# A change to a kernel

A Trainium2 kernel in raw Bass. Each change is traced through the code before it is run; then its result is given, and at the end why.

## The inputs

From the reference program:

~~~python
D_MODEL = 1024
BATCH = 1
SEQ = 256
DEPTH = 2
RMS_EPS = 1e-6
L2_EPS = 1e-6
NEG_INF = -1e30
DN_HEADS = 4
DN_HEAD_DIM = 128
DN_WIDTH = DN_HEADS * DN_HEAD_DIM
DN_CONV = 4
DN_CHUNK = 64
SC_GROUPS = 4
SC_WIDTH = SC_GROUPS * 128
SC_CONV = 3
SWA_Q_HEADS = 16
SWA_KV_HEADS = 2
SWA_HEAD_DIM = 64
SWA_WINDOW = 128
SWA_BLOCK = 128
FFN_DIM = 3584
N_EXPERTS = 8
TOP_K = 2
EXPERT_DIM = 3584
EVEN_IN_SIZES = (DN_WIDTH, DN_WIDTH, DN_WIDTH,
                 DN_WIDTH,
                 DN_HEADS, DN_HEADS,
                 SC_WIDTH, SC_WIDTH, SC_WIDTH)
EVEN_IN = sum(EVEN_IN_SIZES)
EVEN_MIX = DN_WIDTH + SC_WIDTH
ODD_IN_SIZES = (SWA_Q_HEADS * SWA_HEAD_DIM, SWA_KV_HEADS * SWA_HEAD_DIM, SWA_KV_HEADS * SWA_HEAD_DIM)
ODD_IN = sum(ODD_IN_SIZES)
ODD_MIX = SWA_Q_HEADS * SWA_HEAD_DIM
kernel_name = "hybrid_deltanet_shortconv_swa_moe"
_drawn_inputs = setup_inputs
def setup_inputs(seed: int = 0) -> dict:
    key = jax.random.key(seed)
    ks = iter(jax.random.split(key, 32))
    f32 = jnp.float32
    ne = (DEPTH + 1) // 2
    no = DEPTH // 2
    def dense(shape, fan_in):
        return jax.random.normal(next(ks), shape, f32) * (fan_in ** -0.5)
    def gain(shape):
        return 1.0 + 0.05 * jax.random.normal(next(ks), shape, f32)
    x = jax.random.normal(next(ks), (BATCH, SEQ, D_MODEL), f32)
    a_init = jax.random.uniform(next(ks), (ne, DN_HEADS), f32, 1.0, 16.0)
    dt = jnp.exp(jax.random.uniform(next(ks), (ne, DN_HEADS), f32,
                                    float(np.log(1e-3)), float(np.log(1e-1))))
    return {
        "x": x,
        "ev_norm1": gain((ne, D_MODEL)),
        "ev_w_in": dense((ne, D_MODEL, EVEN_IN), D_MODEL),
        "ev_conv_qkv": dense((ne, DN_CONV, 3 * DN_WIDTH), DN_CONV),
        "ev_a_log": jnp.log(a_init),
        "ev_dt_bias": dt + jnp.log(-jnp.expm1(-dt)),
        "ev_o_norm": gain((ne, DN_HEAD_DIM)),
        "ev_conv_sc": dense((ne, SC_CONV, SC_WIDTH), SC_CONV),
        "ev_w_out": dense((ne, EVEN_MIX, D_MODEL), EVEN_MIX),
        "ev_norm2": gain((ne, D_MODEL)),
        "ev_ffn_w1": dense((ne, D_MODEL, FFN_DIM), D_MODEL),
        "ev_ffn_w3": dense((ne, D_MODEL, FFN_DIM), D_MODEL),
        "ev_ffn_w2": dense((ne, FFN_DIM, D_MODEL), FFN_DIM),
        "od_norm1": gain((no, D_MODEL)),
        "od_w_in": dense((no, D_MODEL, ODD_IN), D_MODEL),
        "od_q_norm": gain((no, SWA_HEAD_DIM)),
        "od_k_norm": gain((no, SWA_HEAD_DIM)),
        "od_sinks": 0.5 * jax.random.normal(next(ks), (no, SWA_Q_HEADS), f32),
        "od_w_out": dense((no, ODD_MIX, D_MODEL), ODD_MIX),
        "od_norm2": gain((no, D_MODEL)),
        "od_router": dense((no, D_MODEL, N_EXPERTS), D_MODEL),
        "od_moe_w1": dense((no, N_EXPERTS, D_MODEL, EXPERT_DIM), D_MODEL),
        "od_moe_w3": dense((no, N_EXPERTS, D_MODEL, EXPERT_DIM), D_MODEL),
        "od_moe_w2": dense((no, N_EXPERTS, EXPERT_DIM, D_MODEL), EXPERT_DIM),
    }
def setup_inputs(seed=0):
    import zlib
    import numpy as np
    out = dict(_drawn_inputs(seed))
    spreads = {}
    factors = {'od_q_norm': 2.837, 'od_k_norm': 2.747, 'od_sinks': 16.594}
    for name, (base, spread) in spreads.items():
        noise = np.random.default_rng([zlib.crc32(name.encode()), seed]).standard_normal(out[name].shape)
        drawn = base * np.exp(spread * noise) if base else spread * noise
        out[name] = __import__('jax').numpy.asarray(drawn.astype(out[name].dtype))
    for name, factor in factors.items():
        out[name] = (out[name] * factor).astype(out[name].dtype)
    return out
~~~

## The kernel

This version passes the check below. Parts that the changes do not touch are left out, as marked.

~~~python
from contextlib import ExitStack
import numpy as np
import concourse.bass as bass
from concourse import mybir
F32 = mybir.dt.float32
F32R = mybir.dt.float32r
I32 = mybir.dt.int32
ALU = mybir.AluOpType
ACT = mybir.ActivationFunctionType
AX = mybir.AxisListType
P = 128
D = 1024
T = 256
TT = T // P
KD = D // P
H = 4
GW = 512
F = 3584
NF = F // GW
FC = GW // P
NE = 8
CAP = P
QH, KVH, HD = 16, 2, 64
GRP = QH // KVH
UNIT = KD * GW
HALF = UNIT // 2
NS = 3
EPS = 1e-6
NEG = -1e30
LEVELS = 7
U_Q, U_K, U_V, U_CG, U_XIN, U_BG, U_Z, U_OUT0, U_FFN = 0, 1, 2, 3, 4, 5, 6, 7, 9
U_IN1 = U_FFN + 3 * NF
U_OUT1 = U_IN1 + 3
U_ROUTER = U_OUT1 + 2
U_MOE = U_ROUTER + 1
U_PASS = 3 * NF * NE
EVEN_COL = {U_Q: 0, U_K: 512, U_V: 1024, U_Z: 1536, U_BG: 2056, U_CG: 2568, U_XIN: 3080}
C_ID, C_UI, C_US, C_ONE, C_IOTA, C_MAIN = 0, 128, 256, 384, 512, 640
C_LEV = C_MAIN
C_MASK = C_LEV + LEVELS * P
C_ALL = C_MASK + 2 * P
ARENA = 10304
# ... lines 43 to 57 left out
def band(t, k, n):
    return t[:, 0:k * n].rearrange("p (k n) -> p k n", k=k)
def build_program(nc, a, out):
    with ExitStack() as ctx:
        def sb(name, shape, dt=F32):
            return ctx.enter_context(nc.sbuf_tensor(name, shape, dt))
        def sem(names):
            return [ctx.enter_context(nc.semaphore(n)) for n in names.split()]
        raw = [sb(f"raw{s}", [P, UNIT]) for s in range(NS)]
        whi = [sb(f"whi{s}", [P, UNIT], F32R) for s in range(NS)]
        wlo = [sb(f"wlo{s}", [P, UNIT], F32R) for s in range(NS)]
        xres = sb("xres", [P, TT, D])
        hThi = sb("hThi", [P, KD, T], F32R)
# ... lines 71 to 73 left out
        PT = sb("PT", [P, TT, P], F32R)
# ... lines 75 to 78 left out
        ident, upper, strict, ones, iota = (cst[:, c:c + P] for c in (C_ID, C_UI, C_US, C_ONE, C_IOTA))
        def view(t, at, *shape):
            v = t[:, at:at + int(np.prod(shape))]
            if len(shape) == 1:
                return v
            names = "abcd"[:len(shape)]
            return v.rearrange(f"p ({' '.join(names)}) -> p {' '.join(names)}",
                               **{k: s for k, s in zip(names[1:], shape[1:])})
        def ar(at, *shape):
            return view(arena, at, *shape)
        def sm(at, *shape):
            return view(small, at, *shape)
        def over_heads(x, n=H):
            return x.unsqueeze(1).to_broadcast([P, n, x.shape[1]])
        def along(x, n):
            return x.unsqueeze(2).to_broadcast([P, x.shape[1], n])
        xn = ar(0, TT, D)
        gain = ar(2048, D)
        Q, K, V = ar(0, H, T), ar(1024, H, T), ar(2048, H, T)
        conv_in = [ar(3072 + H * (3 + T) * n, H, 3 + T) for n in range(3)]
        sq = [ar(6180, H, T), ar(3072, H, T)]
        KN = ar(3072, 2, H, P)
# ... lines 101 to 106 left out
        osq = ar(8228, 2, GW)
        S1 = ar(1024, H, P)
        wT = ar(1536, H, P)
        lev = xres[:, 0, 0:LEVELS * P].rearrange("p (n i) -> p n i", i=P)
        rowbuf = [xres[:, 1, n * GW:(n + 1) * GW].rearrange("p (h i) -> p h i", h=H) for n in range(2)]
        Tm, Bm = (ar(8228, H, P), ar(2048, H, P)), (ar(8740, H, P), ar(2560, H, P))
        Aoff, M1 = (ar(9252, H, P), ar(5120, H, P)), (ar(9764, H, P), rowbuf[0])
        eG = ar(5632, H, P)
        rr = sm(320, 2, TT, H)
        bk, so, so2, om, orr = (sm(336 + 8 * n, TT, H) for n in range(5))
        qkv = ar(0, TT, D + 2 * KVH * HD)
        qT = ar(2560, KD, T)
        kdup = ar(4608, TT, KVH, 2, HD)
        kT = ar(5120, KVH, T)
        masks = ar(5632, 2, P)
        hsq = ar(5888, TT, QH + KVH, HD)
        prob = [ar(5888 + 1024 * n, 1024) for n in range(2)]
        probT = [ar(7936 + 1024 * n, 8, P) for n in range(2)]
        sil = ar(2048, TT, GW)
        actf = ar(3072, TT, GW)
        Psel = ar(4096, TT, P)
        lgt = [ar(4352 + 16 * n, TT, NE) for n in range(14)]
        slot_of = ar(4576, TT, NE + 1)
        gates = ar(4594, TT, NE + 1)
        xghi, xglo = hThi[:, :, 0:P], hTlo[:, :, 0:P]
        yhi, ylo = hThi[:, :, P:T], hTlo[:, :, P:T]
        ss, rs = sm(0, TT), sm(2, TT)
        wabhi, wablo = sb("wabhi", [P, KD * 2 * H], F32R), sb("wablo", [P, KD * 2 * H], F32R)
        wab = ar(9400, KD * 2 * H)
        beta, gdec, Gc = sm(24, TT, H), sm(32, TT, H), sm(40, TT, H)
        pre, ey, eb, t4, t5, t6 = (sm(48 + 8 * n, TT, H) for n in range(6))
        kd, kg = sm(96, H), sm(100, H)
        alog, dtb, onorm = sm(104, H), sm(108, H), sm(112, 1)
        convw, scw = sm(116, 3 * H, 4), sm(164, H, 3)
        qnw, knw, sinks = sm(176, HD), sm(240, HD), sm(304, QH)
        hss = sm(320, TT, QH + KVH)
        hrs = sm(356, TT, QH + KVH)
        smax, nmax, rsum, esink = ((sm(392 + 16 * n, QH), sm(24 + 16 * n, QH)) for n in range(4))
        rcol, gcol, cnt = sm(456, TT), sm(458, TT), sm(460, NE)
        ps = [ctx.enter_context(nc.psum_tensor(f"ps{n}", [P, GW], F32)) for n in range(8)]
        H1, H3, TP, Y = ps[0:2], ps[2:4], ps[4:6], ps[6:8]
        def heads(t):
            return t[:, :].rearrange("p (h i) -> p h i", i=P)
        def pairs(t):
            return t[:, :].rearrange("p (k t) -> p k t", k=2)
        raw_full = sem("raw_full0 raw_full1 raw_full2")
        hi_ready, lo_ready, unit_used = sem("hi_ready lo_ready unit_used")
        dve_step, = sem("dve_step")
        x_in, cst_in, par_in, wab_in, lev_in, gain_in, x_again, mask_in = sem(
            "x_in cst_in par_in wab_in lev_in gain_in x_again mask_in")
        n_sq, n_ms, n_rt, xn_ready, hT_ps, hThi_ready, hT_ready = sem(
            "n_sq n_ms n_rt xn_ready hT_ps hThi_ready hT_ready")
        out_ps, out_added = sem("out_ps out_added")
        sil_ready, a_ready, aT_ps, aThi_ready, aTlo_ready, y_done, y_added = sem(
            "sil_ready a_ready aT_ps aThi_ready aTlo_ready y_done y_added")
        steps = {"dve": 0}
        def linker(dve):
            def link(ins):
                steps["dve"] += 1
                ins.then_inc(dve_step, 1)
                dve.wait_ge(dve_step, steps["dve"])
            return link
        def load(sp, u, s, dst, src):
            if not (isinstance(u, int) and u < NS):
                sp.wait_ge(lo_ready, 2 * (u - NS + 1))
            sp.dma_start(dst, src).then_inc(raw_full[s], 16)
        def split_hi(act, u, s, n, size=UNIT):
            act.wait_ge(raw_full[s], 16 * (n + 1))
            if not (isinstance(u, int) and u < NS):
                act.wait_ge(unit_used, u - NS + 1)
            for h in range(2):
                part = slice(h * size // 2, (h + 1) * size // 2)
                act.copy(whi[s][:, part], raw[s][:, part]).then_inc(hi_ready, 1)
        def split_lo(dve, u, s, size=UNIT, halves=(0, 1)):
            for h in halves:
                part = slice(h * size // 2, (h + 1) * size // 2)
                dve.wait_ge(hi_ready, 2 * u + h + 1)
                dve.tensor_tensor(wlo[s][:, part], raw[s][:, part], whi[s][:, part].bitcast(F32),
                                  ALU.subtract).then_inc(lo_ready, 1)
        def hi_u(act, u, size=UNIT):
            split_hi(act, u, u % NS, u // NS, size)
        def lo_u(dve, u, size=UNIT):
            split_lo(dve, u, u % NS, size)
        def product(pe, to, lhi, llo, rhi, rlo, first, last):
            pe.matmul(to, lhi, rhi, start=first, stop=False)
            pe.matmul(to, lhi, rlo, start=False, stop=False)
            return pe.matmul(to, llo, rhi, start=False, stop=last)
        def tokens_by_columns(pe, u, to, tile, n=GW, s=None, left=None, fresh=None):
            s = u % NS if s is None else s
            lh, ll = left or (hThi[:, :, tile * P:tile * P + P], hTlo[:, :, tile * P:tile * P + P])
            wh, wl = band(whi[s], KD, n), band(wlo[s], KD, n)
            for k in range(KD):
                if fresh is not None and k % 2 == 0 and tile == 0:
                    pe.wait_ge(hT_ready, 4 * fresh + k // 2 + 1)
                if k % 4 == 0 and tile == 0:
                    pe.wait_ge(lo_ready, 2 * u + k // 4 + 1)
                ins = product(pe, to, lh[:, k], ll[:, k], wh[:, k], wl[:, k], k == 0, k == KD - 1)
            return ins
        def act_square(act, t, src):
            act.wait_ge(src[0], src[1])
            act.activation(xn[:, t, :], xres[:, t, :], ACT.Square, accum_out=ss[:, t:t + 1]).then_inc(n_sq, 1)
        def act_norm(act, n, src, between=()):
            for t in range(1 if n else 0, TT):
                act_square(act, t, src)
            act.wait_ge(n_ms, n + 1)
            act.activation(rs, ss, ACT.Sqrt).then_inc(n_rt, 1)
            for work in between:
                work()
            for b in range(4):
                act.wait_ge(hT_ps, 4 * n + b + 1)
                act.copy(hThi[:, 2 * b:2 * b + 2, :], pairs(ps[b])).then_inc(hThi_ready, 1)
        def dve_norm(dve, n, link, before=(), between=()):
            for work in before:
                work()
            dve.wait_ge(n_sq, TT * (n + 1))
            dve.tensor_scalar(ss, ss, 1.0 / D, EPS, ALU.mult, ALU.add).then_inc(n_ms, 1)
            dve.wait_ge(n_rt, n + 1)
# ... lines 224 to 231 left out
        def dve_transposed(dve, n0):
            for b in range(4):
                dve.wait_ge(hThi_ready, n0 + b + 1)
                dve.tensor_tensor(hTlo[:, 2 * b:2 * b + 2, :], pairs(ps[b]),
                                  hThi[:, 2 * b:2 * b + 2, :].bitcast(F32), ALU.subtract).then_inc(hT_ready, 1)
        def pe_norm(pe, n):
            for t in range(TT):
                pe.wait_ge(xn_ready, TT * n + t + 1)
                for k in range(KD):
                    ins = pe.transpose(pairs(ps[k // 2])[:, k % 2, t * P:t * P + P],
                                       xn[:, t, k * P:k * P + P], ident)
                    if k % 2 and t == TT - 1:
                        ins.then_inc(hT_ps, 1)
        def even_unit(u):
            if u < U_OUT0:
                return band(raw[u % NS], KD, GW), column_block(a["ev_w_in"][0], EVEN_COL[u])
            return band(raw[u % NS], KD, GW), column_block(a["ev_w_out"][0], (u - U_OUT0) * GW)
        def column_block(w, c0, n=GW):
            return w.rearrange("(k p) n -> p k n", p=P)[:, :, c0:c0 + n]
        def odd_unit(u):
            if u == U_ROUTER:
                return band(raw[u % NS], KD, NE), column_block(a["od_router"][0], 0, NE)
            w, c = ("od_w_in", (u - U_IN1 + 2) % 3) if u < U_OUT1 else ("od_w_out", u - U_OUT1)
            n = GW if u != U_IN1 else GW // 2
            return band(raw[u % NS], KD, n), column_block(a[w][0], c * GW, n)
        w1f, w3f = (a[n][0].rearrange("(k p) n -> p k n", p=P) for n in ("ev_ffn_w1", "ev_ffn_w3"))
        w2f = a["ev_ffn_w2"][0].rearrange("(b c p) n -> b p c n", p=P, c=FC)
        w1m, w3m = (a[n][0].rearrange("e (k p) n -> e p k n", p=P) for n in ("od_moe_w1", "od_moe_w3"))
        w2m = a["od_moe_w2"][0].rearrange("e (b c p) n -> (e b) p c n", p=P, c=FC)
        def ffn_col(w):
            return lambda i: w[:, :, bass.ds(i * GW, GW)]
        def moe_col(w, e):
            return lambda i: w[bass.ds(e, 1), :, :, bass.ds(i * GW, GW)].rearrange("e p k n -> p (e k) n")
        ffn_down = lambda i: w2f[bass.ds(i, 1)].rearrange("b p c n -> p (b c) n")
        def moe_down(e):
            return lambda i: w2m[bass.ds(e * NF + i, 1)].rearrange("b p c n -> p (b c) n")
        def first_loads(sp, u0, w1, w3, order=(0, 1, 2)):
            for n in order:
                load(sp, u0 + n, n, band(raw[n], KD, GW), (w1(0), w3(0), w1(1))[n])
                if order[0] and n == 2:
                    sp.wait_ge(o_ps, 2)
        def swiglu_loads(sp, u0, w1, w3, w2):
            load(sp, u0 + 3, 0, band(raw[0], KD, GW), w3(1))
            load(sp, u0 + 4, 1, band(raw[1], FC, D), w2(0))
            with sp.Fori(2, NF) as i:
                load(sp, u0 + 3 * i - 1, 2, band(raw[2], KD, GW), w1(i))
                load(sp, u0 + 3 * i, 0, band(raw[0], KD, GW), w3(i))
                load(sp, u0 + 3 * i + 1, 1, band(raw[1], FC, D), w2(i - 1))
            load(sp, u0 + 3 * NF - 1, 2, band(raw[2], FC, D), w2(NF - 1))
        def act_silu(act, tiles, u, g):
            act.wait_ge(unit_used, u + 1)
            if not (isinstance(g, int) and g == 0):
                act.wait_ge(a_ready, g)
            for t in range(tiles):
                act.activation(sil[:, t, :], H1[t][:, :], ACT.Silu).then_inc(sil_ready, 1)
        def act_aT(act, g):
            act.wait_ge(aT_ps, g - 2 * NF + 1)
            act.copy(aThi[:, 0], heads(TP[0])).then_inc(aThi_ready, 1)
        def dve_gate(dve, tiles, u, g):
            dve.wait_ge(unit_used, u + 1)
            for t in range(tiles):
                dve.wait_ge(sil_ready, g + t + 1)
                dve.tensor_tensor(actf[:, t, :], sil[:, t, :], H3[t][:, :], ALU.mult).then_inc(a_ready, 1)
        def dve_aT(dve, g):
            dve.wait_ge(aThi_ready, g + 1)
            dve.tensor_tensor(aTlo[:, 0], heads(TP[0]), aThi[:, 0].bitcast(F32), ALU.subtract).then_inc(aTlo_ready, 1)
        def pe_up(pe, u, s, to):
            tokens_by_columns(pe, u, to[:, :], 0, s=s, left=(xghi, xglo)).then_inc(unit_used, 1)
        def pe_turn(pe, g):
            pe.wait_ge(a_ready, g + 1)
            for c in range(FC):
                ins = pe.transpose(TP[0][:, c * P:c * P + P], actf[:, 0, c * P:c * P + P], ident)
            ins.then_inc(aT_ps, 1)
        def down(pe, to, s, half, first, last):
            wh, wl = band(whi[s], FC, D), band(wlo[s], FC, D)
            n = slice(half * GW, half * GW + GW)
            for c in range(FC):
                ins = product(pe, to, aThi[:, 0, c], aTlo[:, 0, c], wh[:, c, n], wl[:, c, n],
                              first and c == 0, last and c == FC - 1)
            return ins
        (pads, wab_hi, wab_lo, ab_done, proj_taken, gates_in, gates_exp, g_ready, gc_ps,
         conv_done, silu_done, l2_sq, l2_ps, l2_ms, l2_rt, row_ready, row_ps, eG_ready,
         diff_ready, dec_exp, nat_ps, nat_ready, kk_ps, kk_taken, qdec_ready, tri_init, aoff_ready,
         m1_ps, m1_ready, upd_ps, T_ready, B_ready, u_ps, u_ready, s1_ps, s1_ready, ws_ps, vnew_ready,
         o_ps, o_sq, o_ssq, o_ms, o_rt, mix_ready, mix_hi, mix_lo) = sem(
            "pads wab_hi wab_lo ab_done proj_taken gates_in gates_exp g_ready gc_ps "
            "conv_done silu_done l2_sq l2_ps l2_ms l2_rt row_ready row_ps eG_ready "
# ... lines 319 to 321 left out
        PROJ = [ps[4:6], ps[6:8], ps[0:2]]
        O = [ps[4], ps[6]]
        ab_chan = ar(9400 + KD * 2 * H, T)[0:2 * H]
        ab_rows, = sem("ab_rows")
        BANKS = [0, 1, 0, 1, 0, 1, 2]
        PAIR = [slice(0, 2), slice(2, 4)]
        NAT = [4, 5, 2, 3]
        BLOCKS = [(t, b) for t in range(TT) for b in range(2)]
        brow_taken, tap_ready = sem("brow_taken tap_ready")
        with nc.Block() as block:
            @block.sync
            def _(sp):
                sp.dma_start(xres[:, :, :], a["x"][0].rearrange("(t p) d -> p t d", p=P)).then_inc(x_in, 16)
                sp.dma_start(gain, a["ev_norm1"].to_broadcast([P, D])).then_inc(gain_in, 16)
                for u in range(U_FFN):
                    load(sp, u, u % NS, *even_unit(u))
                first_loads(sp, U_FFN, ffn_col(w1f), ffn_col(w3f), order=(1, 2, 0))
            @block.scalar
            def _(act):
# ... lines 341 to 350 left out
                act.dma_start(lev, a["consts"][:, C_LEV:C_MASK].rearrange("p (n i) -> p n i", i=P)).then_inc(lev_in, 16)
                def take(n, dst):
                    act.wait_ge(unit_used, n + 1)
                    for b in range(2):
                        act.copy(dst[:, PAIR[b], :], pairs(PROJ[BANKS[n]][b])).then_inc(proj_taken, 1)
                act.wait_ge(gates_in, 1)
                act.activation(ey, ey, ACT.Exp).then_inc(gates_exp, 1)
# ... lines 358 to 419 left out
            def _(dve):
# ... lines 421 to 456 left out
                lo_u(dve, U_CG)
                def row(n, src, tri):
                    dve.tensor_tensor(rowbuf[n % 2], over_heads(tri), along(src, P), ALU.mult).then_inc(row_ready, 1)
                for t in range(TT):
                    row(t, gdec[:, t, :], upper)
                def conv(dst, src, w, taps):
                    if taps == 3:
                        for c in range(H):
                            dve.tensor_scalar(dst[:, c, :], src[:, c, 0:T], w[:, c, 0:1], None, ALU.mult).then_inc(dve_step, 1)
                        steps["dve"] += H
                        dve.wait_ge(dve_step, steps["dve"])
                    for j in range(1, taps):
                        for c in range(H):
                            ins = dve.scalar_tensor_tensor(dst[:, c, :], src[:, c, j:j + T], w[:, c, j:j + 1],
                                                           dst[:, c, :], ALU.mult, ALU.add)
                            if j < taps - 1:
                                ins.then_inc(dve_step, 1)
# ... lines 474 to 489 left out
                dve.tensor_scalar(rr, ps[0][:, 64:64 + 4 * H].rearrange("p (a t h) -> p a t h", a=2, t=TT), EPS, None,
                                  ALU.add).then_inc(l2_ms, 1)
                dve.wait_ge(lo_ready, 2 * U_Z + 2)
                for t in range(TT):
                    dve.wait_ge(row_ps, t + 1)
# ... lines 495 to 521 left out
                for t in range(TT):
                    dve.wait_ge(row_ps, 3 + t)
                    dve.tensor_tensor(Achunk[:, t], heads(ps[6 + t]), Achunk[:, t], ALU.mult).then_inc(brow_taken, 1)
                for n, (dst, scale) in enumerate(((KN[:, 0], kd), (KN[:, 1], kg), (Vn[:, 0], beta[:, 0, :]),
                                                  (Vn[:, 1], beta[:, 1, :]))):
                    dve.wait_ge(nat_ps, n + 1)
                    dve.tensor_tensor(dst, heads(ps[NAT[n]]), along(scale, P), ALU.mult).then_inc(nat_ready, 1)
                dve.wait_ge(brow_taken, 2)
                dve.wait_ge(lev_in, 16)
                def off(n, t, b):
                    return dve.tensor_tensor(Aoff[t][:, PAIR[b]], Achunk[:, t, PAIR[b]], over_heads(lev[:, n], 2),
                                             ALU.mult)
# ... lines 534 to 548 left out
                for n in range(1, LEVELS):
# ... lines 550 to 553 left out
                    if 2 <= n <= 5:
                        u = U_OUT0 + n // 4
                        split_lo(dve, u, u % NS, halves=(n % 2,))
                    for t, b in BLOCKS:
                        j = 4 * (n - 1) + 2 * t + b
# ... lines 559 to 599 left out
            def _(pe):
# ... lines 601 to 609 left out
                def project(n):
                    u = n
                    if n >= 2:
                        pe.wait_ge(proj_taken, 2 * (n - 1))
                    wh, wl = band(whi[u % NS], KD, GW), band(wlo[u % NS], KD, GW)
                    pe.wait_ge(lo_ready, 2 * u + 2)
                    for c in range(H):
                        ch = slice(c * P, c * P + P)
                        to = pairs(PROJ[BANKS[n]][c // 2])[:, c % 2, :]
                        for k in range(KD):
# ... lines 620 to 622 left out
                def rows(n0, bank):
                    for n in range(TT):
                        pe.wait_ge(row_ready, n0 + n + 1)
                        pe.matmul(ps[bank + n][:, :], ones, rowbuf[n].rearrange("p h i -> p (h i)"), start=True,
                                  stop=True).then_inc(row_ps, 1)
# ... lines 628 to 664 left out
                for n in range(4):
                    pe.wait_ge(nat_ready, n + 1)
                    t = n // 2
                    tok = slice(t * P, t * P + P)
                    for h in range(H):
                        ins = pe.matmul(heads(ps[NAT[n]])[:, h, :], K[:, h, tok], (K, Q)[n % 2][:, h, tok],
# ... lines 671 to 739 left out
        with nc.Block() as block:
            u0, n0 = U_FFN, U_FFN // NS
            def unit_of(i):
                return u0 + 3 * i - 1, u0 + 3 * i, u0 + 3 * i + 1
            def down_unit(i):
                return u0 + 3 * NF - 1 if isinstance(i, int) and i == NF - 1 else u0 + 3 * i + 4
            gated_hi, gated_lo = (x[:, :, :, :].rearrange("p t c i -> p t (c i)") for x in (aThi, aTlo))
            Y4 = ps[4:8]
            @block.sync
            def _(sp):
                swiglu_loads(sp, u0, ffn_col(w1f), ffn_col(w3f), ffn_down)
                for u in range(U_IN1, U_IN1 + 3):
                    load(sp, u, u % NS, *odd_unit(u))
            @block.scalar
            def _(act):
                act_norm(act, 1, (out_added, 4))
                act_silu(act, TT, u0, 0)
                def round_gated(i):
                    act.wait_ge(unit_used, u0 + 3 * i + 2)
                    for b in range(2):
                        act.wait_ge(a_ready, 2 * i + b + 1)
                        act.copy(gated_hi[:, b, :], actf[:, b, :]).then_inc(aThi_ready, 1)
# ... lines 762 to 769 left out
                round_gated(NF - 1)
                hi_u(act, U_IN1, UNIT // 2)
                hi_u(act, U_IN1 + 1)
                act.wait_ge(xn_ready, 4)
                act.dma_start(gain, a["od_norm1"].to_broadcast([P, D])).then_inc(gain_in, 16)
                act_square(act, 0, (y_added, 4 * NF - 2))
            @block.vector
            def _(dve):
                link = linker(dve)
                dve_norm(dve, 1, link)
                def add_y(i, part):
                    for n in part:
                        t, h = divmod(n, 2)
                        if n < 3:
                            dve.wait_ge(y_done, 3 * i + n + 1)
                        else:
                            dve.wait_ge(unit_used, down_unit(i) + 1)
                        if not (isinstance(i, int) and i == 0):
                            dve.wait_ge(y_added, 4 * i + n - 3)
                        x = xres[:, t, h * GW:h * GW + GW]
                        dve.tensor_tensor(x, x, Y4[n][:, :], ALU.add).then_inc(y_added, 1)
                def gate(i, w3):
                    if not (isinstance(i, int) and i == 0):
                        dve.wait_ge(aTlo_ready, 2 * i)
                    dve_gate(dve, TT, w3, 2 * i)
                def split_gated(i):
                    for b in range(2):
                        dve.wait_ge(aThi_ready, 2 * i + b + 1)
                        dve.tensor_tensor(gated_lo[:, b, :], actf[:, b, :], gated_hi[:, b, :].bitcast(F32),
                                          ALU.subtract).then_inc(aTlo_ready, 1)
                gate(0, u0 + 1)
                split_lo(dve, u0 + 2, 2)
                def step(i, last):
                    w1, w3, w2 = unit_of(i)
                    split_lo(dve, w3, 0)
                    split_gated(i - 1)
                    split_lo(dve, w2, 1)
                    split_lo(dve, w1 + 3, 2)
                    gate(i, w3)
                    if last:
                        split_gated(i)
                    add_y(i - 1, range(4))
# ... lines 812 to 814 left out
                step(NF - 1, True)
                lo_u(dve, U_IN1, UNIT // 2)
                add_y(NF - 1, (0,))
                split_lo(dve, U_IN1 + 1, (U_IN1 + 1) % NS, halves=(0,))
                add_y(NF - 1, (1,))
                split_lo(dve, U_IN1 + 1, (U_IN1 + 1) % NS, halves=(1,))
                add_y(NF - 1, (2, 3))
            @block.tensor
            def _(pe):
                pe_norm(pe, 1)
                def up(u, s, to, fresh=None):
                    wh, wl = band(whi[s], KD, GW), band(wlo[s], KD, GW)
                    for c in range(FC):
                        ch = slice(c * P, c * P + P)
                        for k in range(KD):
                            if c == 0 and fresh is not None and k % 2 == 0:
                                pe.wait_ge(hT_ready, 4 * fresh + k // 2 + 1)
                            if c == 0 and k % 4 == 0:
                                pe.wait_ge(lo_ready, 2 * u + k // 4 + 1)
                            ins = product(pe, pairs(to[c // 2])[:, c % 2, :], wh[:, k, ch], wl[:, k, ch],
                                          hThi[:, k, :], hTlo[:, k, :], k == 0, k == KD - 1)
                    ins.then_inc(unit_used, 1)
                def down_step(i, s):
                    gh, gl = (x.rearrange("p b (c t) -> p (b c) t", c=2) for x in (gated_hi, gated_lo))
                    wh, wl = band(whi[s], FC, D), band(wlo[s], FC, D)
                    pe.wait_ge(aTlo_ready, 2 * i + 2)
                    pe.wait_ge(lo_ready, 2 * down_unit(i) + 2)
                    for n in range(4):
                        t, h = divmod(n, 2)
                        tok, col = slice(t * P, t * P + P), slice(h * GW, h * GW + GW)
                        if not (isinstance(i, int) and i == 0):
                            pe.wait_ge(y_added, 4 * i + n - 3)
                        for c in range(FC):
                            ins = product(pe, Y4[n][:, :], gh[:, c, tok], gl[:, c, tok], wh[:, c, col], wl[:, c, col],
                                          c == 0, c == FC - 1)
                        ins.then_inc(y_done if n < 3 else unit_used, 1)
                up(u0, 0, H1, fresh=1)
                up(u0 + 1, 1, H3)
                def step(i):
                    w1, w3, w2 = unit_of(i)
                    pe.wait_ge(sil_ready, 2 * i)
                    up(w1, 2, H1)
                    pe.wait_ge(a_ready, 2 * i)
                    up(w3, 0, H3)
                    down_step(i - 1, 1)
# ... lines 860 to 863 left out
        (qkv_ps, qkv_taken, h_sq, h_ms, h_rt, qk_ready, qT_ps, qT_ready, kT_ready, sc_ps, neg_max,
         p_ready, pT_ps, pT_ready, av_ps, es_in, es_exp, ao_ready, aoT_ps, aoT_hi, aoT_lo) = sem(
            "qkv_ps qkv_taken h_sq h_ms h_rt qk_ready qT_ps qT_ready kT_ready sc_ps neg_max "
            "p_ready pT_ps pT_ready av_ps es_in es_exp ao_ready aoT_ps aoT_hi aoT_lo")
        QK = QH + KVH
        def place(h):
            return 2 * (h % 2) + h // 2
        GROUPS = [(QH * HD, 2 * KVH * HD, slice(QH, QK)), (0, GW, slice(0, QH // 2)), (GW, GW, slice(QH // 2, QH))]
        QBANK = [7, 6, 4, 5]
        def heads_of(t, hs):
            return qkv[:, t, hs.start * HD:hs.stop * HD].rearrange("p (h d) -> p h d", d=HD)
        with nc.Block() as block:
            @block.sync
            def _(sp):
                for u in (U_OUT1, U_OUT1 + 1, U_ROUTER):
                    load(sp, u, u % NS, *odd_unit(u))
                first_loads(sp, U_MOE, moe_col(w1m, 0), moe_col(w3m, 0))
            @block.scalar
            def _(act):
                act.dma_start(masks, a["consts"][:, C_MASK:C_ALL].rearrange("p (a i) -> p a i", a=2)).then_inc(mask_in, 16)
                act_norm(act, 2, (y_added, 4 * NF))
                hi_u(act, U_IN1 + 2)
                def take_turned(b):
                    act.wait_ge(qT_ps, b + 2)
                    act.copy(qT[:, 2 * b:2 * b + 2, :], pairs(ps[QBANK[b]])).then_inc(qT_ready, 1)
                for c, (col, n, hs) in enumerate(GROUPS):
                    for t in range(TT):
                        if t == 0:
                            act.wait_ge(qkv_ps, c + 1)
                        else:
                            act.wait_ge(unit_used, U_IN1 + c + 1)
                        act.copy(qkv[:, t, col:col + n], ps[2 * c + t][:, 0:n]).then_inc(qkv_taken, 1)
                    act.wait_ge(qkv_taken, 2 * c + 2)
# ... lines 897 to 903 left out
                    if c == 1:
                        hi_u(act, U_OUT1)
                        hi_u(act, U_OUT1 + 1)
                hi_u(act, U_ROUTER, KD * NE)
                take_turned(2)
                take_turned(3)
# ... lines 910 to 929 left out
            def _(dve):
                link = linker(dve)
                dve_norm(dve, 2, link)
                lo_u(dve, U_IN1 + 2)
                for c, (col, n, hs) in enumerate(GROUPS):
                    if c == 1:
# ... lines 936 to 956 left out
                def masked(j):
# ... lines 958 to 964 left out
                    for b in range(2):
                        s = ps[2 * (j % 2) + b][:, 0:2 * keys].rearrange("p (h k) -> p h k", h=2)
                        link(dve.scalar_tensor_tensor(x[:, 2 * b:2 * b + 2], s, HD ** -0.5, over_heads(m, 2),
                                                      ALU.mult, ALU.add))
                    hs = slice(4 * g, 4 * g + 4)
                    link(dve.tensor_reduce(smax[t][:, hs].rearrange("p (m b) -> p b m", b=2),
                                           x.rearrange("p (b m) k -> p b m k", b=2), AX.X, ALU.max))
                    link(dve.tensor_tensor(smax[t][:, hs], smax[t][:, hs], sinks[:, hs], ALU.max))
                    dve.tensor_scalar(nmax[t][:, hs], smax[t][:, hs], -1.0, None, ALU.mult).then_inc(neg_max, 1)
                def turned(j):
                    t, g = divmod(j, 4)
                    dve.wait_ge(pT_ps, j + 1)
                    if j >= 2:
                        dve.wait_ge(av_ps, j - 1)
                    for b in range(1 + t):
                        ins = dve.tensor_copy(probT[j % 2][:, 4 * b:4 * b + 4, :],
                                              ps[4 + b][:, :].rearrange("p (c i) -> p c i", c=4))
                    ins.then_inc(pT_ready, 1)
                def outputs(t):
                    dve.wait_ge(p_ready, 16 * (t + 1))
                    dve.wait_ge(es_exp, t + 1)
                    link(dve.tensor_tensor(rsum[t], rsum[t], esink[t], ALU.add))
                    link(dve.reciprocal(rsum[t], rsum[t]))
                    dve.wait_ge(av_ps, 4 * t + 4)
                    for b in range(2):
                        dve.tensor_tensor(ao(t, b), ps[6 + b][:, :].rearrange("p (h d) -> p h d", d=HD),
                                          along(rsum[t][:, 8 * b:8 * b + 8], HD), ALU.mult).then_inc(ao_ready, 1)
                def ao(t, b):
                    return qkv[:, t, b * GW:b * GW + GW].rearrange("p (h d) -> p h d", d=HD)
                for t in range(TT):
                    for g in range(4):
# ... lines 996 to 999 left out
                        if j in (1, 2):
                            u = U_OUT1 + 1
                            split_lo(dve, u, u % NS, halves=(j - 1,))
                        if j == 3:
                            lo_u(dve, U_ROUTER, KD * NE)
                        if j:
                            turned(j - 1)
# ... lines 1007 to 1022 left out
            def _(pe):
                pe_norm(pe, 2)
                def turn_q(b):
                    for k in (2 * b, 2 * b + 1):
                        for t in range(TT):
                            ins = pe.transpose(pairs(ps[QBANK[b]])[:, k % 2, t * P:t * P + P],
                                               qkv[:, t, k * P:k * P + P], ident)
                    ins.then_inc(qT_ps, 1)
                for c, (col, n, hs) in enumerate(GROUPS):
                    for t in range(TT):
                        ins = tokens_by_columns(pe, U_IN1 + c, ps[2 * c + t][:, 0:n], t, n=n, fresh=None if c else 2)
                        ins.then_inc((qkv_ps, unit_used)[t], 1)
                    if c == 1:
# ... lines 1036 to 1046 left out
                def scores(j):
                    t, g = divmod(j, 4)
                    if j >= 2:
                        pe.wait_ge(neg_max, j - 1)
                    for h in range(4):
                        hh = 4 * g + h
                        rows = slice(HD * (hh % 2), HD * (hh % 2) + HD)
                        keys = P * (1 + t)
                        at = (h // 2) * keys
                        ins = pe.matmul(ps[2 * (j % 2) + h % 2][:, at:at + keys], qT[rows, hh // 2, t * P:t * P + P],
                                        kT[rows, hh // GRP, 0:keys], start=True, stop=True)
                    ins.then_inc(sc_ps, 1)
                def turn(j):
                    t, g = divmod(j, 4)
                    pe.wait_ge(p_ready, 4 * j + 4)
                    if j:
                        pe.wait_ge(pT_ready, j)
                    for c in range(4 * (1 + t)):
                        ins = pe.transpose(ps[4 + c // 4][:, (c % 4) * P:(c % 4) * P + P],
                                           prob[j % 2][:, c * P:c * P + P], ident)
                    ins.then_inc(pT_ps, 1)
                def values(j):
                    t, g = divmod(j, 4)
                    pe.wait_ge(pT_ready, j + 1)
                    if t and g == 0:
                        pe.wait_ge(ao_ready, 2)
                    for h in range(4):
                        hh = 4 * g + h
                        to = ps[6 + hh // 8][:, (hh % 8) * HD:(hh % 8) * HD + HD]
                        for kb in range(1 + t):
                            v = qkv[:, kb, (QK + hh // GRP) * HD:(QK + hh // GRP + 1) * HD]
                            ins = pe.matmul(to, probT[j % 2][:, place(h) * (1 + t) + kb, :], v, start=kb == 0, stop=kb == t)
                    ins.then_inc(av_ps, 1)
# ... lines 1080 to 1101 left out
        (rt_in, rt_exp, rank_in, rank_ps, flag_ready, sel_ready, xg_ps, xghi_ready,
         xglo_ready, PT_ps, PT_ready, yhi_ready, ylo_ready, sc_done, sc_added, out_sent, rcol_ready,
         gcol_ready) = sem(
            "rt_in rt_exp rank_in rank_ps flag_ready sel_ready xg_ps xghi_ready "
            "xglo_ready PT_ps PT_ready yhi_ready ylo_ready sc_done sc_added out_sent rcol_ready gcol_ready")
        GATHER = [H1[1], H3[1]]
        SCATTER = [H1[1], H3[1], H1[1], H3[1]]
        G0 = 2 * NF
        second = sm(468, TT)
        by_expert = Psel[0:NE].rearrange("p t i -> p (t i)")
        rt_rows, rt_ps = sem("rt_rows rt_ps")
        def slots_of(t):
            return Psel[:, t, :]
        with nc.Block() as block:
            out_t = out[0].rearrange("(t p) d -> p t d", p=P)
            def units(q, e, i):
                u0 = U_MOE + U_PASS * q + 3 * NF * e
                return u0 + 3 * i - 1, u0 + 3 * i, u0 + 3 * i + 1
            def down_unit(q, e):
                return U_MOE + U_PASS * (q + 1) - 1 if isinstance(e, int) and e == NE - 1 else units(q, e, NF)[2]
            def uses(q, e):
                return (U_MOE + U_PASS * q) // NS + NF * e
            def tiles(q, e, i):
                return G0 + NF * NE * q + NF * e + i
            @block.sync
            def _(sp):
                def moe_loads(q):
                    def step(e, i, w1):
                        _, u, _ = units(q, e, i)
                        load(sp, u, 0, band(raw[0], KD, GW), moe_col(w3m, e)(i))
                        load(sp, u + 1, 1, band(raw[1], FC, D), moe_down(e)(i - 1))
                        if w1 is not None:
                            load(sp, u + 2, 2, band(raw[2], KD, GW), w1)
                    def expert(e, last):
                        with sp.Fori(1, NF - 1) as i:
                            step(e, i, moe_col(w1m, e)(i + 1))
                        if last:
                            step(e, NF - 1, None)
                            return
                        step(e, NF - 1, moe_col(w1m, e + 1)(0))
                        u = units(q, e, NF)[1]
                        load(sp, u, 0, band(raw[0], KD, GW), moe_col(w3m, e + 1)(0))
                        load(sp, u + 1, 1, band(raw[1], FC, D), moe_down(e)(NF - 1))
                        load(sp, u + 2, 2, band(raw[2], KD, GW), moe_col(w1m, e + 1)(1))
# ... lines 1146 to 1167 left out
                def gathered(n):
                    act.wait_ge(xg_ps, n + 1)
                    for b in range(2):
                        act.copy(xghi[:, 4 * b:4 * b + 4, :], heads(GATHER[b])).then_inc(xghi_ready, 1)
                def expert_out(q, e):
                    act.wait_ge(unit_used, down_unit(q, e) + 1)
                    for h in range(2):
                        act.copy(yhi[:, 4 * h:4 * h + 4, :], heads(Y[h])).then_inc(yhi_ready, 1)
# ... lines 1176 to 1189 left out
                def next_input(q, e):
                    act.wait_ge(unit_used, units(q, e, NF - 1)[1] + 1)
                    gathered(NE * q + e + 1)
                def expert(q, e):
                    first = isinstance(e, int) and e == 0
                    step(q, e, 1, before_aT=None if first else lambda: expert_out(q, e - 1), split_w1=not first)
                    with act.Fori(2, NF) as i:
                        step(q, e, i)
                    if not (isinstance(e, int) and e == NE - 1):
                        step(q, e, NF, before_w3=lambda: next_input(q, e))
                def moe(q):
                    for n in range(NS) if q else (2,):
                        split_hi(act, U_MOE + U_PASS * q + n, n, uses(q, 0))
                    gathered(NE * q)
                    act_silu(act, 1, U_MOE + U_PASS * q, tiles(q, 0, 0))
                    expert(q, 0)
                    with act.Fori(1, NE - 1) as e:
                        expert(q, e)
                    expert(q, NE - 1)
                    split_hi(act, down_unit(q, NE - 1), 2, uses(q, NE) - 1)
                    act_aT(act, tiles(q, NE, -1))
                    expert_out(q, NE - 1)
# ... lines 1212 to 1218 left out
            def _(dve):
# ... lines 1220 to 1223 left out
                it = iota[:, 0:NE]
                dve.wait_ge(unit_used, U_ROUTER + 1)
                dve.tensor_copy(by_expert, ps[4][0:NE, 0:T]).then_inc(rt_rows, 1)
                dve.wait_ge(rt_ps, 1)
                link(dve.tensor_copy(lg, ps[5][:, 0:TT * NE].rearrange("p (t n) -> p t n", t=TT)))
                v = [sm(472 + 2 * n, TT) for n in range(4)]
                def best(x, value, index, onehot):
                    link(dve.tensor_reduce(value, x, AX.X, ALU.max))
                    link(dve.tensor_tensor(eq, x, along(value, NE), ALU.is_lt))
                    link(dve.scalar_tensor_tensor(tmp, eq, float(P), over_heads(it, TT), ALU.mult, ALU.add))
                    link(dve.tensor_reduce(index, tmp, AX.X, ALU.min))
                    link(dve.tensor_tensor(onehot, over_heads(it, TT), along(index, NE), ALU.is_equal))
# ... lines 1236 to 1259 left out
                def select(q, e, n):
                    if not (isinstance(n, int) and n == 0):
                        dve.wait_ge(PT_ps, n)
                        dve.wait_ge(sel_ready, 2 * n)
                    link2(dve.tensor_copy(rcol, slot_of[:, :, bass.ds(e, 1)].rearrange("p t n -> p (t n)")), n)
                    for t in range(TT):
                        dve.tensor_scalar(slots_of(t), iota, float(CAP * q), rcol[:, t:t + 1], ALU.add,
                                          ALU.is_equal).then_inc(sel_ready, 1)
                def link2(ins, n):
                    ins.then_inc(rcol_ready, 1)
                    dve.wait_ge(rcol_ready, n + 1)
                def gathered(n):
                    for b in range(2):
                        dve.wait_ge(xghi_ready, 2 * n + b + 1)
                        dve.tensor_tensor(xglo[:, 4 * b:4 * b + 4, :], heads(GATHER[b]),
                                          xghi[:, 4 * b:4 * b + 4, :].bitcast(F32), ALU.subtract).then_inc(xglo_ready, 1)
                def turned(n):
                    dve.wait_ge(PT_ps, n + 1)
                    dve.tensor_copy(PT[:, :, :], TP[1][:, 0:TT * P].rearrange("p (t i) -> p t i", t=TT)).then_inc(PT_ready, 1)
                def expert_out(n):
                    for h in range(2):
                        dve.wait_ge(yhi_ready, 2 * n + h + 1)
                        dve.tensor_tensor(ylo[:, 4 * h:4 * h + 4, :], heads(Y[h]),
                                          yhi[:, 4 * h:4 * h + 4, :].bitcast(F32), ALU.subtract).then_inc(ylo_ready, 1)
                def scattered(e, n, part):
                    if part[0] == 0:
                        dve.tensor_copy(gcol, gates[:, :, bass.ds(e, 1)].rearrange("p t n -> p (t n)")).then_inc(gcol_ready, 1)
                        dve.wait_ge(gcol_ready, n + 1)
                    for j in part:
                        t, h = divmod(j, 2)
                        dve.wait_ge(sc_done, 4 * n + j + 1)
                        x = xres[:, t, h * GW:h * GW + GW]
                        dve.scalar_tensor_tensor(x, SCATTER[j][:, :], gcol[:, t:t + 1], x, ALU.mult,
                                                 ALU.add).then_inc(sc_added, 1)
                    if part[-1] == 3:
                        dve.wait_ge(sc_added, 4 * n + 4)
# ... lines 1296 to 1315 left out
                    def slots():
                        turned(n)
                        if not last:
                            select(q, e + 1, n + 1)
# ... lines 1320 to 1350 left out
            def _(pe):
                pe_norm(pe, 3)
                s = U_ROUTER % NS
                wh, wl = band(whi[s], KD, NE), band(wlo[s], KD, NE)
                pe.wait_ge(lo_ready, 2 * U_ROUTER + 2)
                for k in range(KD):
                    if k % 2 == 0:
# ... lines 1358 to 1373 left out
                def gather(n):
                    pe.wait_ge(sel_ready, 2 * n + 2)
                    for k in range(KD):
                        for t in range(TT):
                            ins = pe.matmul(heads(GATHER[k // 4])[:, k % 4, :], xn[:, t, k * P:k * P + P],
                                            slots_of(t), start=t == 0, stop=t == 1)
                    ins.then_inc(xg_ps, 1)
                def turn_slots(n):
                    for t in range(TT):
                        ins = pe.transpose(TP[1][:, t * P:t * P + P], slots_of(t), ident)
                    ins.then_inc(PT_ps, 1)
                def down_product(g, u, s, first, last):
                    pe.wait_ge(aTlo_ready, g + 1)
                    pe.wait_ge(lo_ready, 2 * u + 2)
                    for h in range(2):
                        ins = down(pe, Y[h][:, :], s, h, first, last)
                    ins.then_inc(unit_used, 1)
                def scatter(n, part):
                    if part[0] == 0:
                        pe.wait_ge(ylo_ready, 2 * n + 2)
                        pe.wait_ge(PT_ready, n + 1)
                    for j in part:
                        t, h = divmod(j, 2)
                        if j >= 2:
                            pe.wait_ge(sc_added, 4 * n + j - 1)
                        to = SCATTER[j][:, :]
                        pe.matmul(to, PT[:, t, :], yhi[:, 4 * h:4 * h + 4, :], start=True, stop=False)
                        pe.matmul(to, PT[:, t, :], ylo[:, 4 * h:4 * h + 4, :], start=False, stop=True).then_inc(sc_done, 1)
# ... lines 1402 to 1416 left out
                def expert(q, e):
                    n = NE * q + e
                    first, last = (isinstance(e, int) and e == x for x in (0, NE - 1))
                    step(q, e, 1, scat=None if first else lambda part: scatter(n - 1, part), start=True,
                         turn_last=first)
                    turn_slots(n)
                    step(q, e, 2, gath=None if last else lambda: gather(n + 1))
                    with pe.Fori(3, NF) as i:
                        step(q, e, i)
                    if not last:
                        pe.wait_ge(xglo_ready, 2 * n + 4)
                        step(q, e, NF, stop=True)
# ... lines 1429 to 1447 left out
_INS = ["x", "ev_norm1", "ev_w_in", "ev_w_out", "ev_norm2", "ev_ffn_w1", "ev_ffn_w3", "ev_ffn_w2",
        "od_norm1", "od_w_in", "od_w_out", "od_norm2", "od_router", "od_moe_w1", "od_moe_w3", "od_moe_w2"]
def layout(inputs):
    arrays = {n: np.ascontiguousarray(inputs[n]) for n in _INS}
    row = lambda v: np.broadcast_to(np.asarray(v).reshape(1, -1), (P, np.asarray(v).size))
    arrays["params"] = np.ascontiguousarray(np.concatenate([
        row(inputs["ev_a_log"]), row(inputs["ev_dt_bias"]), np.asarray(inputs["ev_o_norm"]).reshape(P, 1),
        np.zeros((P, 3), np.float32),
        np.asarray(inputs["ev_conv_qkv"])[0].reshape(4, 3 * H, P).transpose(2, 1, 0).reshape(P, 12 * H),
        np.asarray(inputs["ev_conv_sc"])[0].reshape(3, H, P).transpose(2, 1, 0).reshape(P, 3 * H),
        row(inputs["od_q_norm"]), row(inputs["od_k_norm"]), row(inputs["od_sinks"])], axis=1))
    arrays["consts"] = constants()
    return arrays
def kernel(**inputs):
    import concourse.bacc as bacc
    from concourse.bass_utils import run_bass_kernel_spmd
    nc = bacc.Bacc("TRN2", target_bir_lowering=False, num_devices=1, dynamic_dma_scratch_size=1024)
    arrays = layout(inputs)
    aps = {n: nc.dram_tensor(f"in_{n}", v.shape, F32, kind="ExternalInput").ap() for n, v in arrays.items()}
    out = nc.dram_tensor("out", (1, T, D), F32, kind="ExternalOutput").ap()
    build_program(nc, aps, out)
    r = run_bass_kernel_spmd(nc, [{f"in_{n}": v for n, v in arrays.items()}], core_ids=[0])
    return r.results[0]["out"]
~~~

## The check

Each version is built for the chip and then run in the instruction-level simulator with its race detector on. The run must end, and the outputs must be finite and agree with the reference within bounds. A version can fail by a data race, a semaphore race, a deadlock, NaN or inf, wrong values, a read of memory that it has not written, or a refusal by the build. The simulator fills memory that was never written with NaN and refuses most reads of bytes that still belong to an earlier tile.

## Change 1, to the kernel above

~~~diff
--- before.py
+++ after.py
@@ -149,7 +149,7 @@
             return t[:, :].rearrange("p (h i) -> p h i", i=P)
         def pairs(t):
             return t[:, :].rearrange("p (k t) -> p k t", k=2)
-        raw_full = sem("raw_full0 raw_full1 raw_full2")
+        raw_full = [sem(f"raw_full{s}_first raw_full{s}_rest") for s in range(NS)]
         hi_ready, lo_ready, unit_used = sem("hi_ready lo_ready unit_used")
         dve_step, = sem("dve_step")
         x_in, cst_in, par_in, wab_in, lev_in, gain_in, x_again, mask_in = sem(
@@ -167,14 +167,18 @@
                 dve.wait_ge(dve_step, steps["dve"])
             return link
         def load(sp, u, s, dst, src):
-            if not (isinstance(u, int) and u < NS):
-                sp.wait_ge(lo_ready, 2 * (u - NS + 1))
-            sp.dma_start(dst, src).then_inc(raw_full[s], 16)
+            half = dst.shape[1] // 2
+            for h in range(2):
+                if not (isinstance(u, int) and u < NS):
+                    short = isinstance(u, int) and u - NS in (U_IN1, U_ROUTER)
+                    sp.wait_ge(lo_ready, 2 * (u - NS) + (2 if short else h + 1))
+                part = slice(h * half, (h + 1) * half)
+                sp.dma_start(dst[:, part], src[:, part]).then_inc(raw_full[s][h], 16)
         def split_hi(act, u, s, n, size=UNIT):
-            act.wait_ge(raw_full[s], 16 * (n + 1))
             if not (isinstance(u, int) and u < NS):
                 act.wait_ge(unit_used, u - NS + 1)
             for h in range(2):
+                act.wait_ge(raw_full[s][h], 16 * (n + 1))
                 part = slice(h * size // 2, (h + 1) * size // 2)
                 act.copy(whi[s][:, part], raw[s][:, part]).then_inc(hi_ready, 1)
         def split_lo(dve, u, s, size=UNIT, halves=(0, 1)):
~~~

### Trace

1. The hunks.
 - `raw_full` becomes three pairs of semaphores, `raw_full{s}_first` and `raw_full{s}_rest`.
 - `load` issues two DMAs, one per half of dim 1. Each has its own `lo_ready` threshold and its own semaphore. A flag `short` covers the loads whose predecessor is `U_IN1` or `U_ROUTER`.
 - `split_hi` waits on `unit_used` first and then, inside the half loop, on `raw_full[s][h]`. The buffers touched are `raw[s]` (written) and `whi[s]` (timing only).

2. Names. `sem("a b")` returns a list of two, so `raw_full[s][h]` indexes a semaphore. The printed users of `raw_full` are only `load` and `split_hi`, and both are changed. Lines left out could hold another user, which cannot be judged here. The printed semaphore lists hold 31 + 46 + 3 + 21 + 20 = 121 names, and three more make 124. That is under the 256 on the core, of which some are reserved, so there is likely room.

3. Constants. NF = 7, so U_FFN = 9, U_IN1 = 30, U_OUT1 = 33, U_ROUTER = 35, U_MOE = 36. UNIT = 4096 words and the halves are 2048.

4. Do the DMA halves match the copy halves?
 - `band(raw, KD, GW)` is [128, 8, 512]. Half is 4, so part 0 is words 0:2048, equal to `slice(0, size // 2)`.
 - `band(raw, FC, D)` is [128, 4, 1024]. Half is 2, again 0:2048.
 - U_IN1 is [128, 8, 256]. Part 0 is 0:1024 and part 1 is 1024:2048, and its `hi_u` passes `UNIT // 2`, giving halves of 1024.
 - The router is [128, 8, 8]. Parts are 0:32 and 32:64, and `hi_u(act, U_ROUTER, KD * NE)` halves 64 the same way.
 All four coincide.

5. Source slices. `column_block` gives p, k, n, and `src[:, part]` takes the same k rows as the destination. `moe_col` ends in "p (e k) n" with e of count 1, so dim 1 is k of 8. `moe_down` and `ffn_down` give "p (b c) n" with b of count 1, so dim 1 is 4. The partition stays dim 0 on the SBUF side, and later steps stay in the row. The shapes agree.

6. Write after read in `raw[s]`, full predecessor. Load u half h waits for `2 * (u - 3) + h + 1`. For u = 3 that is 1, then 2. `split_lo` of unit 0 half 0 raises `lo_ready` to 1 after reading `raw[0][:, 0:2048]`, and it waited for `hi_ready` 1, so the ACT copy of that half is complete too. A middle trip, FFN i = 3: load of unit 17 (slot 2) waits for 29 and 30, and unit 14's halves bring exactly those. DVE splits units in ascending order in `step`: `split_lo(dve, w3, 0)`, `w2`, `w1 + 3`, i.e. 3i, 3i+1, 3i+2. In the delta phase, n = 2, 3, 4, 5 gives unit 7 half 0, unit 7 half 1, unit 8 half 0, unit 8 half 1. The counter therefore names halves in order, and all increments come from DVE, whose queue is strict FIFO.

7. Short predecessor. Unit 33 follows unit 30 in slot 0. Its first DMA covers words 0:2048, which include both halves of U_IN1. With a threshold of 61, the second half (1024:2048) would be exposed. `u - NS in (U_IN1, U_ROUTER)` is true for 33, so both DMAs wait for 62. Unit 38 follows the router: 38 - 3 = 35, threshold 72 for both. Is u a Python int at these places? Unit 33 comes from `for u in (U_OUT1, ...)`, and 38 from `first_loads(sp, U_MOE, ...)`, both ints. No symbolic u has a short predecessor: the FFN loop begins at unit 14, and MoE loads begin at unit 39, whose predecessor is 36.

8. A short load over a full predecessor. Unit 30 over 27: part 1 is words 1024:2048, which lie in the first half of 27; it waits for 56, which is later than needed. Part 0 is 0:1024, waits for 55, and lies in that half. Unit 35 over 32: 0:32 waits for 65, 32:64 for 66. Both are covered.

9. Other tenants of raw buffers. `first_loads(... order=(1, 2, 0))` loads 10, 11, then waits `o_ps` 2 and loads 9. That wait still stands before both DMAs of unit 9. Unit 10's first DMA may now start at 15 instead of 16, but it touches only the half of `raw[1]` that unit 7 has finished. The view definitions left out are not decided by this, and a tenant after unit 7 would have been hit at 16 as well.

10. Can one semaphore have two DMAs in flight? The skill's DMA page warns that two in-flight DMAs sharing a semaphore can pass a wait early. `raw_full[s][0]` gets a second DMA only after `lo_ready` for half 0 of unit u-3, which follows `hi_ready`, which follows `act.wait_ge(raw_full[s][h], 16 * (n + 1))`. So each is full and consumed before the next. The two halves of one load are in flight together but on different semaphores.

11. Counts. Slot 0 gets units 0, 3, ..., 30. Unit 30 is the 11th and n = 10 waits for 176 = 16 * 11, on each semaphore. MoE's `uses(q, e)` is (36 + 168q)/3 + 7e; unit 36 has n = 12 and is the 13th in slot 0. One increment of 16 per load and half keeps it right.

12. ACT order. `unit_used` is still awaited before the first write to `whi[s]`. Copy h waits for its own DMA. `split_lo` h waits for `hi_ready` of that h, and PE waits on `lo_ready` for k // 4 or for both halves, so k 0-3 need only half 0. That is consistent for the FC bands too, where `down_step` waits for both.

13. Deadlock. SP's first wait is lower than the old one by one and its second equals it, so SP never waits for more than before. ACT waits for the same two events plus the second DMA, whose own `lo_ready` wait names unit u-3. No new cycle appears.

14. Weighing. The riskiest new access is the first-half DMA of unit 33 over the 1024:2048 words of U_IN1, closed by `2 if short`. The remaining doubt is in omitted lines that may name `raw_full`. The forecast is that the version passes.

Verdict before the run: it passes the check (chance of passing: 93 in 100).

### Result

The version passed the check. It also gave the right result on a Trainium2 chip.

## Why change 1 passed

A near version failed with a data race:

~~~text
RaceCondition: Single-core race (core 0)
WRITE(raw2) without proper synchronization with prior op READ(raw2) which is DVE instruction #417, but this WRITE is only synchronized with DVE instructions through #416. The current op is SDMA packets on HWDGE queue of SP (qSPDynamicHW) engines 0,1,2,3,4,5,6,7,8,9,10,11,12,13,14,15 (#78 on engine 0).
Prior Instruction I-3539 : DVE TensorTensor wait:S[hi_ready]>=72 out=[dt.float32r@wlo2_set+32:[[4096, 128], [1, 32]]] in=[dt.float32@raw2_set+32:[[4096, 128], [1, 32]], dt.float32@whi2_set+32:[[4096, 128], [1, 32]]] op=AluOpType.subtract  update:S[lo_ready]++1
[cut]
~~~

From that version to this one:

~~~diff
--- before.py
+++ after.py
@@ -171,5 +171,6 @@
             for h in range(2):
                 if not (isinstance(u, int) and u < NS):
-                    sp.wait_ge(lo_ready, 2 * (u - NS) + h + 1)
+                    short = isinstance(u, int) and u - NS in (U_IN1, U_ROUTER)
+                    sp.wait_ge(lo_ready, 2 * (u - NS) + (2 if short else h + 1))
                 part = slice(h * half, (h + 1) * half)
                 sp.dma_start(dst[:, part], src[:, part]).then_inc(raw_full[s][h], 16)
~~~

Unit 35 (`U_ROUTER`) fills only words 0:64 of `raw[2]`, and its copies and splits work in halves of 32. Unit 38 reuses that slot with full halves of 2048 words, so its first DMA alone overwrites everything unit 35 left there. Its wait must therefore cover both router halves: 2 * 35 + 2 = 72. The flag `short` gives that, because `u` is the plain int 38 in `first_loads(sp, U_MOE, ...)`.

The near version used `h + 1` alone, so the first DMA waited for 71. Its message names a DVE subtract reading `raw2_set+32`, 32 words, after `S[hi_ready]>=72`. That is unit 35, half 1, whose increment makes `lo_ready` 72. The SP write was ordered only through DVE #416, and the unordered read is #417. The message does not number the write's unit; by slot and threshold it is 38.

The rule comes from the code and the message: a partial reload must be ordered after every reader of the words it overwrites, measured in the old tenant's layout. For a full-size unit over a full-size predecessor, with no other tenant in between, the halves coincide, so `h + 1` suffices. For a short unit loaded over a full one, both parts lie in the old first half. Separate `raw_full[s][h]` semaphores keep the two in-flight DMAs from filling each other's count, as the Trainium skill's DMA page requires.

The trace in hindsight. The forecast was right. Step 7 decided it: unit 38 follows the router and both DMAs wait for 72.

Step 13 is false in "SP's first wait is lower than the old one by one": for units 33 and 38 it equals the old value, 62 and 72. The absence of a new cycle still holds.

Step 14 ranked unit 33 riskiest, while the near run raced at raw2, unit 38 over 35. Unit 30 is split in the earlier `nc.Block()`, so the block boundary likely orders unit 33 even at 61.

Step 9 rested on left-out views of the raw buffers, and step 2 on left-out users of `raw_full`. The pass shows no such fault in the simulated run.

To carry over. When one buffer load is split into parts with their own waits, compare each part's word range with the previous tenant's layout, and test every reuse where the old tenant was smaller than the new one.
